# A change to a kernel

A Trainium2 kernel in raw Bass. Each change is traced through the code before it is run; then its result is given, and at the end why.

## The inputs

From the reference program:

~~~python
D_MODEL = 1024
BATCH = 1
SEQ = 512
DEPTH = 1
D_A = 512
HEAD_DIM_A = 128
N_HEADS_A = D_A // HEAD_DIM_A
CHUNK_A = 64
N_HEADS_B = 8
HEAD_DIM_B = 64
D_B = N_HEADS_B * HEAD_DIM_B
IDX_HEADS = 8
IDX_DIM = 64
TOPK_MAX = 256
Q_BLOCK = 128
N_BUCKETS = 32
MAX_DISTANCE = 128
ALPHA = (2 * DEPTH) ** 0.25
BETA = (8 * DEPTH) ** -0.25
LN_EPS = 1e-5
RMS_EPS = 1e-6
SPLITS = [D_A, D_A, D_A, D_A, D_B, D_B, D_B, D_B, IDX_HEADS * IDX_DIM, IDX_DIM, IDX_HEADS, D_MODEL, D_MODEL]
N_IN = sum(SPLITS)
kernel_name = "hgrn2_dsa_gated_hybrid_deepnorm"
_drawn_inputs = setup_inputs
def setup_inputs(seed: int = 0) -> dict:
    key = jax.random.key(seed)
    ks = jax.random.split(key, 12)
    f32 = jnp.float32
    x = jax.random.normal(ks[0], (BATCH, SEQ, D_MODEL), f32)
    w_in = jax.random.normal(ks[1], (DEPTH, D_MODEL, N_IN), f32) * D_MODEL ** -0.5
    b_in = jax.random.normal(ks[2], (DEPTH, N_IN), f32) * 0.02
    w_up_a = jax.random.normal(ks[3], (DEPTH, D_A, D_MODEL), f32) * (D_A ** -0.5) * BETA
    w_up_b = jax.random.normal(ks[4], (DEPTH, D_B, D_MODEL), f32) * (D_B ** -0.5) * BETA
    w_out = jax.random.normal(ks[5], (DEPTH, D_MODEL, D_MODEL), f32) * (D_MODEL ** -0.5) * BETA
    lb_logits = jax.random.normal(ks[6], (DEPTH, D_A), f32) * 0.5
    norm_a_g = 1.0 + 0.02 * jax.random.normal(ks[7], (DEPTH, D_A), f32)
    rel_bias = jax.random.normal(ks[8], (N_BUCKETS, N_HEADS_B), f32) * 0.5
    ln_g = 1.0 + 0.02 * jax.random.normal(ks[9], (DEPTH, D_MODEL), f32)
    ln_b = 0.02 * jax.random.normal(ks[10], (DEPTH, D_MODEL), f32)
    return {"x": x, "w_in": w_in, "b_in": b_in, "w_up_a": w_up_a, "w_up_b": w_up_b, "w_out": w_out,
            "lb_logits": lb_logits, "norm_a_g": norm_a_g, "rel_bias": rel_bias, "ln_g": ln_g, "ln_b": ln_b}
def setup_inputs(seed=0):
    import zlib
    import numpy as np
    out = dict(_drawn_inputs(seed))
    spreads = {}
    factors = {'b_in': 8.0,
     'w_up_b': 2.876,
     'norm_a_g': 8.0,
     'rel_bias': 8.0,
     'ln_g': 2.845,
     'ln_b': 2.92}
    for name, (base, spread) in spreads.items():
        noise = np.random.default_rng([zlib.crc32(name.encode()), seed]).standard_normal(out[name].shape)
        drawn = base * np.exp(spread * noise) if base else spread * noise
        out[name] = __import__('jax').numpy.asarray(drawn.astype(out[name].dtype))
    for name, factor in factors.items():
        out[name] = (out[name] * factor).astype(out[name].dtype)
    return out
~~~

## The kernel

This version passes the check below. Parts that the changes do not touch are left out, as marked.

~~~python
from contextlib import ExitStack
import numpy as np
import concourse.bass as bass
from concourse import mybir
F32 = mybir.dt.float32
F32R = mybir.dt.float32r
I32 = mybir.dt.int32
ALU = mybir.AluOpType
ACT = mybir.ActivationFunctionType
P = 128
D_MODEL, SEQ, DEPTH = 1024, 512, 1
D_A = D_B = 512
HEADS_A, HEADS_B, HEADS_I = 4, 8, 8
TOPK = min(256, SEQ // 4)
BUCKETS, MAX_DISTANCE = 32, 128
ALPHA = (2 * DEPTH) ** 0.25
LN_EPS, RMS_EPS = 1e-5, 1e-6
KT = D_MODEL // P
TB = SEQ // P
UW = 256
QSCALE = 64 ** -0.5
WSCALE = HEADS_I ** -0.5
NEG = -1e30
TAKEN = -3e38
F_FLOOR = -40.0
SEG = 64
NSEG = SEQ // SEG
LEVELS = (64, 32, 16, 8, 4, 2, 1)
UNITS = ["kiwi", "qi0", "qi1", "zb0", "zb1", "za0", "za1", "qb0", "kb0", "vb0", "qb1", "kb1", "vb1",
         "ia0", "ia1", "fa0", "qa0", "fa1", "qa1", "ga0", "ga1", "ga2", "ga3",
         "gb0", "gb1", "up0", "gb2", "up1", "gb3", "up2", "up3"]
NMAIN = len(UNITS)
NOUT = 4
NU = NMAIN + NOUT
COLUMNS = {"qa": 0, "fa": 512, "ia": 1024, "za": 1536, "qb": 2048, "kb": 2560, "vb": 3072, "zb": 3584,
           "qi": 4096, "ki": 4608, "wi": 4672, "ga": 4680, "gb": 5704}
WKI = 64 + HEADS_I
NPROJ = [sum(n != "kiwi" and not n.startswith("up") for n in UNITS[:u]) for u in range(NMAIN + 1)]
DOTS = [(b, h) for b in range(1, TB) for h in range(HEADS_I)]
ITEMS = [(b, 4 * g + h) for g in range(2) for b in range(TB) for h in range(4)]
GROUPS = [(g, b) for g in range(2) for b in range(TB)]
QK0 = len(DOTS)
TREE0 = QK0 + len(ITEMS)
N_CONSTS = 6
T5W = SEQ + P
TREE = [("diag", 0), ("diag", 1), ("lv", 0), ("128", 0), ("256", 0), ("256", 1),
        ("lv", 1), ("lv", 2), ("lv", 3), ("lv", 4), ("lv", 5), ("lv", 6)]
NTREE = len(TREE)
Q_DOTS = 4 * 3
Q_ITEM = [39 + i if i < 16 else 55 + 2 * (i - 16) // 3 for i in range(len(ITEMS))]
Q_GROUP = [Q_ITEM[4 * n + 3] + 4 for n in range(len(GROUPS))]
Q_PREP = (68, 78)
Q_TREE = (74, 83)
Q_MERGE = 4 * UNITS.index("gb0")
TURNS = sorted([(q + 1, 0, i) for i, q in enumerate(Q_ITEM)] + [(q, 1, n) for n, q in enumerate(Q_GROUP)])
TURNS = [t[1:] for t in TURNS]
ROUNDS = TOPK // 8
def topk_rounds():
    plan = {}
    for b, first, per in ((1, 18, 1.8), (2, 27, 1.8), (3, 36, 1.8)):
        for r in range(ROUNDS):
            plan.setdefault(first + int(r / per), []).append((b, r))
    return plan
def hybrid_kernel(nc, x_t, x_tok, w_units, w_kiwi, b_cols, b_ia, b_vb, lb_cols, g_cols, rel_bias,
                  ln_g, ln_b, one_hot, ident, causal, tree_masks, out):
    with ExitStack() as ctx:
        def sb(name, shape, dt=F32, stack=ctx):
            return stack.enter_context(nc.sbuf_tensor(name, shape, dt))
        def sem(name):
            return ctx.enter_context(nc.semaphore(name))
        x_hi, x_lo = (sb(n, [P, KT, SEQ], F32R) for n in ("x_hi", "x_lo"))
        w_raw = sb("w_raw", [P, 2, KT * UW])
        w_hi, w_lo = (sb(n, [P, 2, KT, UW], F32R) for n in ("w_hi", "w_lo"))
        id_sb = sb("id_sb", [P, P])
        causal_sb = sb("causal_sb", [P, P])
        ones_sb = sb("ones_sb", [P, P])
        masks_sb = sb("masks_sb", [P, len(LEVELS) - 2, 64], I32)
        bias = sb("bias", [P, 2 * NMAIN])
        bias_q = sb("bias_q", [P, 2 * NMAIN])
        bias_ia, bias_vb = sb("bias_ia", [P, D_A]), sb("bias_vb", [P, D_B])
        w_idx = sb("w_idx", [P, TB, HEADS_I])
        lb = sb("lb", [P, 7, HEADS_A])
        g_a = sb("g_a", [P, HEADS_A])
        eps = sb("eps", [P, 2])
        best8 = sb("best8", [P, 8])
        nmax = sb("nmax", [P, 2])
        prob_sum, prob_rcp = sb("prob_sum", [P, 2, 4]), sb("prob_rcp", [P, 2, 4])
        stats, aggr, rstd = sb("stats", [P, TB, 2, 6]), sb("aggr", [P, TB, 2]), sb("rstd", [P, TB, 2])
        z_a = sb("z_a", [P, HEADS_A, SEQ])
        z_b = sb("z_b", [P, HEADS_B // 2, SEQ])
        U1 = 78 * 1024 + 512
        with ExitStack() as s:
            k_hi2, k_lo2 = sb("k_hi2", [P, SEQ], F32R, s), sb("k_lo2", [P, SEQ], F32R, s)
            with ExitStack() as s2:
                q_hl = sb("q_hl", [P, HEADS_I, SEQ], F32R, s2)
            q_b, k_b = sb("q_b", [P, 4, SEQ], stack=s), sb("k_b", [P, 4, SEQ], stack=s)
            score = {b: sb(f"score{b}", [P, (b + 1) * P], stack=s) for b in range(1, TB)}
            wi_t = score[TB - 1][64:WKI, :]
            relus = sb("relus", [P, 2, SEQ], stack=s)
            v_b = sb("v_b", [P, TB, D_B], stack=s)
            t5 = sb("t5", [P, HEADS_B, SEQ], stack=s)
            pen = {b: sb(f"pen{b}", [P, (b + 1) * P], stack=s) for b in range(1, TB)}
            logit = sb("logit", [P, 2, SEQ], stack=s)
            prob = sb("prob", [P, 2, SEQ], stack=s)
            prob_t = sb("prob_t", [P, 2, SEQ], stack=s)
            o_tok = sb("o_tok", [P, 2, 4 * 64], stack=s)
        with ExitStack() as s:
            cum = sb("cum", [P, HEADS_A, SEQ], stack=s)
            q_a = sb("q_a", [P, HEADS_A, SEQ], stack=s)
            k_a = sb("k_a", [P, 2, SEQ], stack=s)
            q_r, k_l = sb("q_r", [P, 2, SEQ], stack=s), sb("k_l", [P, 2, SEQ], stack=s)
            dec = sb("dec", [P, 2, 2 * SEQ], stack=s)
            q_c = sb("q_c", [P, 2, 2, SEQ // 2], stack=s)
            k_c = sb("k_c", [P, 2, 2 * SEQ], stack=s)
            far = sb("far", [P, 4, 2, SEQ // 2], stack=s)
            far_f = sb("far_f", [P, 4, 2, 4], stack=s)
            att = sb("att", [P, 2, TB, SEQ], stack=s)
            reset = sb("reset", [P, SEQ], stack=s)
            far_g = sb("far_g", [P, 2, NSEG], stack=s)
            square = sb("square", [P, 2, SEQ], stack=s)
        with ExitStack() as s:
            o_hi, o_lo = (sb(n, [P, 8, SEQ], F32R, s) for n in ("o_hi", "o_lo"))
            m_hi, m_lo = (sb(n, [P, KT, SEQ], F32R, s) for n in ("m_hi", "m_lo"))
            g_b = sb("g_b", [P, 4, SEQ], stack=s)
            mix = sb("mix", [P, 2, SEQ], stack=s)
        with ExitStack() as s:
            y_sb = sb("y_sb", [P, TB, D_MODEL], stack=s)
        sb("over", [P, U1 // 4])
        with ExitStack() as s:
            v_a = sb("v_a", [P, TB, D_A], stack=s)
            gate_a = sb("gate_a", [P, KT, SEQ], stack=s)
        with ExitStack() as s:
            hot_sb, table = sb("hot_sb", [BUCKETS, T5W], stack=s), sb("table", [HEADS_B, T5W], stack=s)
            rel_sb = sb("rel_sb", [BUCKETS, HEADS_B], stack=s)
            sb("under", [P, 2048 - 2 * T5W - HEADS_B], stack=s)
            x_raw = sb("x_raw", [P, KT, SEQ], stack=s)
        with ExitStack() as s:
            ln_gb = sb("ln_gb", [P, 2, D_MODEL], stack=s)
            x_res = sb("x_res", [P, TB, D_MODEL], stack=s)
        ps = [ctx.enter_context(nc.psum_tensor(f"bank{i}", [P, 512], F32)) for i in range(8)]
        proj_bank, log_bank, turn_bank, out_bank = ps[0:2], ps[2:4], ps[4:6], ps[6:8]
        up_bank = log_bank + turn_bank
        y_bank = [out_bank + proj_bank, log_bank + turn_bank]
        t5_rep = nc.dram_tensor("t5_rep", [P, HEADS_B, T5W], F32).ap()
        x_in = [sem(f"x_in{k}") for k in range(KT)]
        w_in = [[sem(f"w_in{j}_{a}") for a in range(2)] for j in range(2)]
        early_in = sem("early_in")
        k_hi_done, q_hi_done, wi_done, kiwi_out, k_twice = (
            sem(n) for n in ("k_hi_done", "q_hi_done", "wi_done", "kiwi_out", "k_twice"))
        consts_in, table_in, rep_out, t5_in = sem("consts_in"), sem("table_in"), sem("rep_out"), sem("t5_in")
        ln_in = sem("ln_in")
        res_in = [sem(f"res_in{t}") for t in range(TB)]
        y_out = sem("y_out")
        table_full, table_done = sem("table_full"), sem("table_done")
        pool_set, bias_q_done = sem("pool_set"), sem("bias_q_done")
        lb_step, lb_exp, lb_log, dve_step = (sem(n) for n in ("lb_step", "lb_exp", "lb_log", "dve_step"))
        x_hi_done, x_lo_done = sem("x_hi_done"), sem("x_lo_done")
        hi_done, lo_done = sem("hi_done"), sem("lo_done")
        part_done = sem("part_done")
        proj_out = [sem(f"proj_out{j}") for j in range(2)]
        log_full, log_out = sem("log_full"), [sem(f"log_out{j}") for j in range(2)]
        turn_full, turn_out = sem("turn_full"), [sem(f"turn_out{j}") for j in range(2)]
        pv_done, recur_done = sem("pv_done"), sem("recur_done")
        out_out = [sem(f"out_out{j}") for j in range(2)]
        up_out = [sem(f"up_out{j}") for j in range(4)]
        w_idx_done, relu_used, pen_done = sem("w_idx_done"), sem("relu_used"), sem("pen_done")
        logit_pre, exp_done, rcp_done = sem("logit_pre"), sem("exp_done"), sem("rcp_done")
        z_sig, gate_a_done = sem("z_sig"), sem("gate_a_done")
        f_dve, f_act, cum_done, k_done = (sem(n) for n in ("forget_dve", "forget_act", "cum_done", "k_done"))
        seg_decay, rl_done, near_done = sem("seg_decay"), sem("rl_done"), sem("near_done")
        reset_set, far_f_step, far_f_done, far_done = (sem(n) for n in ("reset_set", "far_f_step", "far_f_done", "far_done"))
        dist_pool, dist_dve = sem("dist_pool"), sem("dist_dve")
        fac_done, qk_done = sem("fac_done"), sem("qk_done")
        sq_done, rms_done, branch_a = (sem(n) for n in ("sq_done", "rms_done", "branch_a"))
        o_hi_done, o_lo_done = sem("o_hi_done"), sem("o_lo_done")
# ... lines 176 to 179 left out
        def unit_width(u):
            return WKI if u < NMAIN and UNITS[u] == "kiwi" else UW
        def raw(u):
            w = unit_width(u)
            return w_raw[:, u % 2, 0:KT * w].rearrange("p (k n) -> p k n", k=KT)
        def split_target(u, over_x, ring):
            if NMAIN <= u < NMAIN + 2:
                c = (u - NMAIN) * UW
                return over_x[:, :, c:c + UW]
            return ring[:, u % 2, :, 0:unit_width(u)]
        def wait_split_target(eng, u):
            gb3, up2, up3 = (UNITS.index(n) for n in ("gb3", "up2", "up3"))
            last = {NMAIN: gb3, NMAIN + 1: gb3, NMAIN + 2: up2, NMAIN + 3: up3}.get(u, u - 2)
            if last >= 0:
                eng.wait_ge(part_done, 2 * last + (2 if last else 1))
        def wait_proj_out(eng, name, i):
            eng.wait_ge(proj_out[i], NPROJ[UNITS.index(name)] + 1)
        def wait_log_out(eng, idx):
            eng.wait_ge(log_out[idx % 2], idx // 2 + 1)
        def wait_turn_out(eng, idx):
            eng.wait_ge(turn_out[idx % 2], idx // 2 + 1)
        def item_turn(i):
            return TURNS.index((0, i))
        def group_turn(n):
            return TURNS.index((1, n))
        def wait_tree_out(eng, p):
            wait_log_out(eng, TREE0 + NTREE * (p + 1) - 2)
            wait_log_out(eng, TREE0 + NTREE * (p + 1) - 1)
        def wait_lvl_multiplied(eng, p, lv):
            eng.wait_ge(log_full, TREE0 + NTREE * p + TREE.index(("lv", lv)) + 1)
        def items_at(q):
            return [i for i in range(len(ITEMS)) if Q_ITEM[i] == q]
        def groups_at(q):
            return [n for n in range(len(GROUPS)) if Q_GROUP[n] == q]
        def rows(h):
            return slice(64 * (h % 2), 64 * (h % 2) + 64)
        def queries(b):
            return slice(b * P, b * P + P)
        def tree_at(q):
            return [(p, n) for p in range(2) for n in range(NTREE) if Q_TREE[p] + n // 2 == q]
        def flat(ap):
            return ap.rearrange("p a t -> p (a t)")
        def groups(tile, h):
            return tile.rearrange("p (n w) -> p n w", w=2 * h)
        def strided(base, dims):
            return bass.AP(base.tensor, base.offset, [list(base.ap[0])] + dims)
        def att_blocks(a, h=None):
            step = SEQ + P
            if h is None:
                return strided(att[:, a, 0, 0:P], [[step, TB], [1, P]])
            return strided(att[:, a, 0, h:P], [[step, TB], [2 * h, 64 // h], [1, h]])
        def z_part(n):
            return (z_b if n < 4 else z_a)[:, n % 4, :]
        def wait_dist(eng, p, lv):
            if lv % 2:
                eng.wait_ge(dist_dve, 3 * p + lv // 2 + 1)
            else:
                eng.wait_ge(dist_pool, 4 * p + lv // 2 + 1)
        def part_out_at(q):
            u, i = (q // 4 - 1, 1) if q % 4 == 0 else (q // 4, 0)
            if u < 0 or q % 2 or not UNITS[u][2:].isdigit():
                return None
            return UNITS[u][:2], 2 * int(UNITS[u][2]) + i
        def merged_at(q):
            part = part_out_at(q)
            return part[1] if part and part[0] == "up" else None
        def level_distance(engine, p, lv):
            h = LEVELS[lv]
            c = groups(flat(cum[:, 2 * p:2 * p + 2, :]), h)
            return engine.tensor_tensor(groups(dec[:, lv % 2, :], h), c,
                                        c[:, :, h - 1:h].broadcast_to([P, 2 * SEQ // (2 * h), 2 * h]), ALU.subtract)
        block = ctx.enter_context(nc.Block())
        @block.sync
        def _(sp):
            for k in range(KT):
                sp.dma_start(x_raw[:, k, :], x_t[:, k, :]).then_inc(x_in[k], 16)
            for u in range(1, NU):
                if u >= 2:
                    sp.wait_ge(lo_done, 4 * (u - 1))
                unit = w_units[u - 1]
                for a in range(2):
                    c = slice(a * KT // 2 * UW, (a + 1) * KT // 2 * UW)
                    sp.dma_start(w_raw[:, u % 2, c], unit[:, c]).then_inc(w_in[u % 2][a], 16)
                if u == 3:
                    sp.wait_ge(table_done, 2)
                    sp.dma_start(t5_rep.rearrange("p h d -> h p d"),
                                 table[:].unsqueeze(1).broadcast_to([HEADS_B, P, T5W])).then_inc(rep_out, 16)
                if u == 5:
                    sp.wait_ge(rep_out, 16)
                    skewed = bass.AP(t5_rep.tensor, t5_rep.offset + P - 1,
                                     [[HEADS_B * T5W - 1, P], [T5W, HEADS_B], [1, SEQ]])
                    sp.dma_start(t5[:], skewed).then_inc(t5_in, 16)
            sp.wait_ge(recur_done, HEADS_A)
            sp.dma_start(ln_gb[:, 0, :], ln_g.partition_broadcast(P)).then_inc(ln_in, 16)
            sp.dma_start(ln_gb[:, 1, :], ln_b.partition_broadcast(P)).then_inc(ln_in, 16)
            sp.wait_ge(mix_done, KT)
            for t in range(TB):
                sp.dma_start(x_res[:, t, :], x_tok[t]).then_inc(res_in[t], 16)
            for t in range(TB):
                for half in range(2):
                    c = slice(half * 512, half * 512 + 512)
                    sp.wait_ge(y_done, 2 * t + half + 1)
                    sp.dma_start(out[t][:, c], y_sb[:, t, c]).then_inc(y_out, 16)
            sp.wait_ge(y_out, 16 * 2 * TB)
        @block.tensor
        def _(pe):
            def split_product(dst, a_hi, a_lo, b_hi, b_lo, first, last):
                nc.tensor.matmul(dst, a_hi, b_hi, start=first, stop=False)
                nc.tensor.matmul(dst, a_hi, b_lo, start=False, stop=False)
                return nc.tensor.matmul(dst, a_lo, b_hi, start=False, stop=last)
            def wait_piece(u, k):
                if k % 2 == 0:
                    pe.wait_ge(lo_done, 4 * u + k // 2 + 1)
                if u == 0:
                    pe.wait_ge(x_lo_done, k + 1)
            def wait_bank(u, i):
                if u == 1 and i == 1:
                    pe.wait_ge(kiwi_out, 1)
                if NPROJ[u]:
                    pe.wait_ge(proj_out[i], NPROJ[u])
            def quarter_f(u, i, j):
                bank = proj_bank[1 if UNITS[u] == "kiwi" else i]
                if j == 0:
                    wait_bank(u, i)
                c = slice(i * P, min(i * P + P, unit_width(u)))
                for k in range(4 * j, 4 * j + 4):
                    if i == 0:
                        wait_piece(u, k)
                    mm = split_product(bank[0:c.stop - c.start, :], w_hi[:, u % 2, k, c], w_lo[:, u % 2, k, c],
                                       x_hi[:, k, :], x_lo[:, k, :], k == 0, k == KT - 1)
                if j == 1:
                    mm.then_inc(part_done, 1)
            def quarter_t(u, i, j):
                if j == 0:
                    wait_bank(u, i)
                tk = queries(2 * i + j)
                for k in range(KT):
                    if i == 0 and j == 0:
                        wait_piece(u, k)
                    mm = split_product(proj_bank[i][:, j * UW:(j + 1) * UW], x_hi[:, k, tk], x_lo[:, k, tk],
                                       w_hi[:, u % 2, k, :], w_lo[:, u % 2, k, :], k == 0, k == KT - 1)
                if j == 1:
                    mm.then_inc(part_done, 1)
            def turn_wi():
                pe.wait_ge(wi_done, 1)
                pe.wait_ge(early_in, 32)
                for t in range(TB):
                    mm = nc.tensor.transpose(turn_bank[0][:, t * HEADS_I:(t + 1) * HEADS_I], wi_t[:, queries(t)],
                                             id_sb[64:WKI, 64:WKI])
                mm.then_inc(part_done, 1)
            def quarter_up(u, i, j):
                fill = 2 * (2 * int(UNITS[u][2]) + i) + j
                if fill < 2:
                    wait_log_out(pe, TREE0 + 2 * NTREE - 2 + fill)
                    pe.wait_ge(o_hi_done, 2 * (j + 1))
                    pe.wait_ge(o_lo_done, 2 * (j + 1))
                elif fill < 4:
                    wait_turn_out(pe, len(TURNS) + HEADS_A - 4 + fill)
                else:
                    pe.wait_ge(up_out[fill % 4], fill // 4)
                c = slice(i * P, i * P + P)
                for k in range(4 * j, 4 * j + 4):
                    if i == 0:
                        wait_piece(u, k)
                    mm = split_product(up_bank[fill % 4][:], w_hi[:, u % 2, k, c], w_lo[:, u % 2, k, c],
                                       o_hi[:, k, :], o_lo[:, k, :], k % 4 == 0, k % 4 == 3)
                if j == 1:
                    mm.then_inc(part_done, 1)
            def log_slot(idx):
                if idx >= 2:
                    wait_log_out(pe, idx - 2)
                return log_bank[idx % 2]
            def dots(i):
                b, h = DOTS[i]
                dst = log_slot(i)
                if i == 0:
                    for name in ("qi0", "qi1"):
                        wait_proj_out(pe, name, 0)
                        wait_proj_out(pe, name, 1)
                    pe.wait_ge(k_twice, 2)
                n = (b + 1) * P
                nc.tensor.matmul(dst[:, 0:n], q_hl[:, h, queries(b)], k_hi2[:, 0:n], start=True, stop=False)
                nc.tensor.matmul(dst[:, 0:n], q_hl[rows(h), h, queries(b)], k_lo2[rows(h), 0:n],
                                 start=False, stop=True).then_inc(log_full, 1)
            def scores(i):
                b, h = ITEMS[i]
                dst = log_slot(QK0 + i)
                if b == 0 and h % 2 == 0:
                    wait_proj_out(pe, f"qb{h // 4}", h // 2 % 2)
                    wait_proj_out(pe, f"kb{h // 4}", h // 2 % 2)
                n = (b + 1) * P
                nc.tensor.matmul(dst[:, 0:n], q_b[rows(h), h // 2, queries(b)], k_b[rows(h), h // 2, 0:n],
                                 start=True, stop=True).then_inc(log_full, 1)
            def turn_probs(i):
                b, h = ITEMS[i]
                n = item_turn(i)
                pe.wait_ge(exp_done, i + 1)
                if n >= 2:
                    wait_turn_out(pe, n - 2)
                for c in range(b + 1):
                    mm = nc.tensor.transpose(turn_bank[n % 2][:, queries(c)], prob[:, i % 2, queries(c)], id_sb[:])
                mm.then_inc(turn_full, 1)
            def attend(i):
                b, h = ITEMS[i]
                n = i // 4
                wait_turn_out(pe, item_turn(i))
                if b == 0 and h % 4 == 0:
                    wait_proj_out(pe, f"vb{h // 4}", 0)
                    wait_proj_out(pe, f"vb{h // 4}", 1)
                if h % 4 == 0 and n >= 2:
                    pe.wait_ge(out_out[n % 2], n // 2)
                for c in range(b + 1):
                    mm = nc.tensor.matmul(out_bank[n % 2][:, h % 4 * 64:h % 4 * 64 + 64], prob_t[:, i % 2, queries(c)],
                                          v_b[:, c, h * 64:h * 64 + 64], start=(c == 0), stop=(c == b),
                                          skip_group_check=True)
                mm.then_inc(pv_done, 1)
            def turn_group(n):
                m = group_turn(n)
                pe.wait_ge(out_out[n % 2], n // 2 + 1)
                wait_turn_out(pe, m - 2)
                for c in range(2):
                    mm = nc.tensor.transpose(turn_bank[m % 2][:, queries(c)], o_tok[:, n % 2, queries(c)], id_sb[:])
                mm.then_inc(turn_full, 1)
            def tree(p, n):
                kind, m = TREE[n]
                idx = TREE0 + NTREE * p + n
                dst = log_slot(idx)
                if kind == "diag":
                    pe.wait_ge(k_done, 2 * (p + 1))
                    for t in range(TB):
                        mm = nc.tensor.matmul(dst[:, queries(t)], k_a[:, m, queries(t)],
                                              q_a[:, 2 * p + m, queries(t)], start=True, stop=True)
                elif kind == "lv":
                    if m == 0:
                        pe.wait_ge(near_done, 2 * p + 2)
                    else:
                        pe.wait_ge(qk_done, 2 * (6 * p + m))
                    for a in range(2):
                        for t in range(TB):
                            c = (a * TB + t) * 64
                            if m == 0:
                                parts = ((k_l[:, a, t * P:t * P + 64], q_r[:, a, t * P + 64:t * P + P], 0, 0),)
                            else:
                                key = k_c[:, (m - 1) % 2, a * SEQ + t * P:a * SEQ + t * P + P]
                                query = q_c[:, (m - 1) % 2, a, t * 64:t * 64 + 64]
                                parts = ((key, query, 0, 0),)
                                if m == 1:
                                    parts = ((key[:, 0:32], query[:, 0:32], 0, 0),
                                             (key[:, 64:96], query[:, 32:64], 64, 32))
                            for keys, later, row, col in parts:
                                mm = nc.tensor.matmul(dst[row:row + keys.shape[-1], c + col:c + col + later.shape[-1]],
                                                      keys, later, start=True, stop=True)
                elif kind == "128":
                    pe.wait_ge(far_done, 6 * p + 4)
                    for a in range(2):
                        for t in range(2):
                            mm = nc.tensor.matmul(dst[:, queries(2 * a + t)], far[:, 0, a, queries(t)],
                                                  far[:, 1, a, queries(t)], start=True, stop=True)
                else:
                    pe.wait_ge(far_done, 6 * p + 6)
                    for t in range(2):
                        mm = nc.tensor.matmul(dst[:, t * 256:t * 256 + 256], far[:, 2, m, queries(t)],
                                              far[:, 3, m, :], start=True, stop=True)
                mm.then_inc(log_full, 1)
            def recur(h):
                bank = out_bank[h % 2]
                pe.wait_ge(out_out[h % 2], len(GROUPS) // 2 + h // 2)
                wait_tree_out(pe, h // 2)
                if h == 0:
                    wait_proj_out(pe, "ia1", 0)
                    wait_proj_out(pe, "ia1", 1)
                for s in range(TB):
                    mm = nc.tensor.matmul(bank[:, s * P:SEQ], v_a[:, s, queries(h)], att[:, h % 2, s, s * P:SEQ],
                                          start=(s == 0), stop=(s == TB - 1), skip_group_check=True)
                mm.then_inc(recur_done, 1)
            def mean_square(h):
                i = len(TURNS) + h
                pe.wait_ge(sq_done, h + 1)
                wait_turn_out(pe, i - 2)
                nc.tensor.matmul(turn_bank[i % 2][:], ones_sb[:], square[:, h % 2, :], start=True,
                                 stop=True).then_inc(turn_full, 1)
            def side(q):
                if q == 4:
                    turn_wi()
                for i in range(2 * (q - Q_DOTS), 2 * (q - Q_DOTS) + 2):
                    if 0 <= i < len(DOTS):
                        dots(i)
                for i in items_at(q - 1):
                    turn_probs(i)
                for n in groups_at(q):
                    turn_group(n)
                for i in items_at(q):
                    scores(i)
                for i in items_at(q - 2):
                    attend(i)
                for p, n in tree_at(q):
                    tree(p, n)
                for h in range(HEADS_A):
                    if q == Q_TREE[h // 2] + 7:
                        recur(h)
                    if q == Q_TREE[h // 2] + 8:
                        mean_square(h)
            def t5_table():
                pe.wait_ge(table_in, 32)
                pe.wait_ge(w_idx_done, 1)
                for c in range(2):
                    mm = nc.tensor.matmul(turn_bank[c][0:HEADS_B, 0:T5W // 2], rel_sb[:],
                                          hot_sb[:, c * T5W // 2:(c + 1) * T5W // 2], start=True, stop=True)
                mm.then_inc(table_full, 1)
            for u, name in enumerate(UNITS):
                for q in range(4):
                    i, j = q // 2, q % 2
                    if name.startswith("up"):
                        quarter_up(u, i, j)
                    elif name[:2] in ("vb", "ia"):
                        quarter_t(u, i, j)
                    elif name != "kiwi" or i == 0:
                        quarter_f(u, i, j)
                    if (u, q) == (1, 3):
                        t5_table()
                        pe.wait_ge(pool_set, 1)
                    side(4 * u + q)
            for half in range(2):
                pe.wait_ge(lo_done, 4 * (NMAIN + 2 * half + 2))
                for t in range(TB):
                    bank = y_bank[half][t]
                    if half == 0 and t < 2:
                        pe.wait_ge(out_out[t], len(GROUPS) // 2 + 2)
                    elif half == 0:
                        pe.wait_ge(proj_out[t - 2], NPROJ[NMAIN])
                    else:
                        pe.wait_ge(up_out[t], 2 * KT // 4)
                    for k in range(KT):
                        if half == 0 and t == 0:
                            pe.wait_ge(m_lo_done, k + 1)
                        m = m_hi[:, k, queries(t)], m_lo[:, k, queries(t)]
                        if half == 0:
                            mm = split_product(bank[:], *m, x_hi[:, k, :], x_lo[:, k, :], k == 0, k == KT - 1)
                        else:
                            mm = split_product(bank[:].rearrange("p (s n) -> p s n", s=2), *m,
                                               w_hi[:, :, k, :], w_lo[:, :, k, :], k == 0, k == KT - 1)
                    mm.then_inc(y_full, 1)
        @block.scalar
        def _(act):
            def round_tiles(u, k):
                nc.scalar.activation(split_target(u, x_hi, w_hi)[:, k, :], raw(u)[:, k, :],
                                     ACT.Copy).then_inc(hi_done, 1)
            def split_hi(u, a):
                if u == 0:
                    act.wait_ge(w_in[0][0], 16)
                else:
                    act.wait_ge(w_in[u % 2][a], 16 * (u // 2 + (a == 0 or u % 2)))
                if a == 0:
                    wait_split_target(act, u)
                round_tiles(u, slice(4 * a, 4 * a + 4))
            def leave_bank(u, i):
                name = UNITS[u]
                kind = name[:2]
                if kind in ("vb", "ia", "up") or (name == "kiwi" and i == 1):
                    return
                act.wait_ge(part_done, 2 * u + i + 1)
                tile = 0 if name == "kiwi" else 2 * int(name[2]) + i
                c = 2 * u + i
                func, b_col, scale = ACT.Identity, bias[:, c:c + 1], 1.0
                if kind == "ki":
                    nc.scalar.activation(k_hi2[0:64, :], proj_bank[1][0:64, :], ACT.Identity,
                                         bias=bias[0:64, c:c + 1]).then_inc(k_hi_done, 1)
                    nc.scalar.activation(wi_t, proj_bank[1][64:WKI, :], ACT.Identity,
                                         bias=bias[64:WKI, c:c + 1]).then_inc(wi_done, 1)
                    nc.scalar.preload_act_table_set("sigmoid_and_others")
                    return
                elif kind == "qi":
                    for h in (2 * tile, 2 * tile + 1):
                        nc.scalar.activation(q_hl[rows(h), h, :], proj_bank[i][rows(h), :], ACT.Identity,
                                             bias=bias[rows(h), c:c + 1]).then_inc(q_hi_done, 1)
                    return
                elif kind == "qb":
                    dst, b_col, scale = q_b[:, tile, :], bias_q[:, c:c + 1], QSCALE
                    act.wait_ge(bias_q_done, 1)
                elif kind == "kb":
                    dst = k_b[:, tile, :]
                elif kind in ("zb", "za"):
                    n = 2 * (u - UNITS.index("zb0")) + i
                    if n == 0:
                        act.wait_ge(x_lo_done, KT)
                    nc.scalar.activation(gate_a[:, n, :], proj_bank[i][:], ACT.Sigmoid, bias=b_col).then_inc(z_sig, 1)
                    return
                elif kind in ("fa", "qa"):
                    dst = (cum if kind == "fa" else q_a)[:, tile, :]
                    if name == "fa0" and i == 0:
                        act.wait_ge(pen_done, TB - 1)
                elif kind == "ga":
                    dst = gate_a[:, tile, :]
                    if tile == 0:
                        wait_proj_out(act, "za1", 0)
                        wait_proj_out(act, "za1", 1)
                else:
                    dst, func = g_b[:, tile % 4, :], ACT.Sigmoid
                    if tile == 0:
                        act.wait_ge(branch_a, HEADS_A)
                    elif tile >= 4:
                        act.wait_ge(mix_done, tile - 3)
                nc.scalar.activation(dst, proj_bank[i][:], func, bias=b_col, scale=scale).then_inc(proj_out[i], 1)
            def relu(i):
                b, h = DOTS[i]
                act.wait_ge(log_full, i + 1)
                if i >= 2:
                    act.wait_ge(relu_used, i - 1)
                n = (b + 1) * P
                nc.scalar.activation(relus[:, i % 2, 0:n], log_bank[i % 2][:, 0:n], ACT.Relu,
                                     scale=QSCALE).then_inc(log_out[i % 2], 1)
            def softmax_exp(i):
                b, h = ITEMS[i]
                wait_log_out(act, QK0 + i)
                if i >= 2:
                    act.wait_ge(turn_full, item_turn(i - 2) + 1)
                if i >= 8:
                    act.wait_ge(rcp_done, i // 4 - 1)
                n = (b + 1) * P
                nc.scalar.activation(prob[:, i % 2, 0:n], logit[:, i % 2, 0:n], ACT.Exp,
                                     bias=nmax[:, i % 2:i % 2 + 1], scale=-1.0,
                                     accum_out=prob_sum[:, i // 4 % 2, h % 4:h % 4 + 1]).then_inc(exp_done, 1)
# ... lines 602 to 627 left out
            def near_factors(p):
                act.wait_ge(cum_done, 2 * (p + 1))
                cp = cum[:, 2 * p:2 * p + 2, :]
                if p:
                    act.wait_ge(far_f_done, p)
                    wait_lvl_multiplied(act, 0, 0)
                    act.wait_ge(far_done, 6)
                nc.scalar.activation(far_g[:], cp[:, :, SEG - 1::SEG], ACT.Exp).then_inc(seg_decay, 1)
                nc.scalar.activation(q_r[:], cp, ACT.Exp).then_inc(rl_done, 1)
                wait_dist(act, p, 0)
                nc.scalar.activation(flat(k_l[:]), dec[:, 0, :], ACT.Exp).then_inc(rl_done, 1)
            def level_factors(p, lv):
                wait_dist(act, p, lv)
                h = LEVELS[lv]
                v = groups(dec[:, lv % 2, :], h)
                nc.scalar.activation(v[:, :, h:2 * h], v[:, :, h:2 * h], ACT.Exp).then_inc(fac_done, 1)
                nc.scalar.activation(v[:, :, 0:h], v[:, :, 0:h], ACT.Exp, scale=-1.0).then_inc(fac_done, 1)
# ... lines 645 to 662 left out
            def squares(h):
                act.wait_ge(recur_done, h + 1)
                if h >= 2:
                    act.wait_ge(branch_a, h - 1)
                nc.scalar.activation(square[:, h % 2, :], out_bank[h % 2][:], ACT.Square).then_inc(sq_done, 1)
            def inverse_rms(h):
                i = len(TURNS) + h
                act.wait_ge(turn_full, i + 1)
                nc.scalar.activation(square[:, h % 2, :], turn_bank[i % 2][:], ACT.Ln,
                                     bias=eps[:, 0:1]).then_inc(turn_out[i % 2], 1)
                wait_turn_out(act, i)
                nc.scalar.activation(square[:, h % 2, :], square[:, h % 2, :], ACT.Exp,
                                     scale=-0.5).then_inc(rms_done, 1)
            def round_merged(m):
                act.wait_ge(mix_done, m + 1)
                nc.scalar.activation(m_hi[:, m, :], mix[:, m % 2, :], ACT.Copy).then_inc(m_hi_done, 1)
            def side(q):
                for i in range(2 * (q - Q_DOTS), 2 * (q - Q_DOTS) + 2):
                    if 0 <= i < len(DOTS):
                        relu(i)
                for i in items_at(q):
                    softmax_exp(i)
                for p, n in tree_at(q + 1):
# ... lines 686 to 711 left out
            act.dma_start(hot_sb[:], one_hot).then_inc(table_in, 16)
            for dst, src in ((lb[:, 0, :], lb_cols), (g_a[:], g_cols), (causal_sb[:], causal), (masks_sb[:], tree_masks),
                             (bias_ia[:], b_ia.partition_broadcast(P)), (bias_vb[:], b_vb.partition_broadcast(P))):
                act.dma_start(dst, src).then_inc(consts_in, 16)
            split_hi(1, 0)
            split_hi(1, 1)
            act.wait_ge(pool_set, 1)
            act.wait_ge(early_in, 32)
            for q in range(4 * NMAIN):
# ... lines 721 to 727 left out
                elif u >= NMAIN - 2:
                    split_hi(u + 2 + (u == NMAIN - 1), j - 2)
                if q == Q_ITEM[0] - 2:
                    nc.scalar.preload_act_table_set("natural_log_exp_and_others")
                    act.wait_ge(lb_step, 1)
# ... lines 733 to 760 left out
        def _(dve):
            steps = [0]
            def link(ins):
                steps[0] += 1
                ins.then_inc(dve_step, 1)
                dve.wait_ge(dve_step, steps[0])
            def split_x(k):
                dve.wait_ge(x_in[k], 16)
                nc.vector.tensor_copy(x_hi[:, k, :], x_raw[:, k, :]).then_inc(x_hi_done, 1)
                dve.wait_ge(x_hi_done, k + 1)
                nc.vector.tensor_tensor(x_lo[:, k, :], x_raw[:, k, :], x_hi[:, k, :].bitcast(F32),
                                        ALU.subtract).then_inc(x_lo_done, 1)
            def lower_bound():
                nc.vector.tensor_tensor(lb[:, 1, :], lb[:, 0, :], lb[:, 0, :], ALU.subtract).then_inc(lb_step, 1)
                dve.wait_ge(lb_exp, 1)
                nc.vector.reciprocal(lb[:, 3, :], lb[:, 2, :]).then_inc(lb_step, 1)
                dve.wait_ge(lb_step, 2)
                nc.vector.tensor_tensor(lb[:, 4, :], lb[:, 2, :], lb[:, 3, :], ALU.mult).then_inc(lb_step, 1)
                dve.wait_ge(lb_step, 3)
                nc.vector.tensor_tensor(lb[:, 5, :], lb[:, 4, :], lb[:, 4, :], ALU.subtract).then_inc(lb_step, 1)
                dve.wait_ge(lb_step, 4)
            def leave_bank(u, i):
                name = UNITS[u]
                kind = name[:2]
                if name == "kiwi" and i == 0:
                    dve.wait_ge(k_hi_done, 1)
                    dve.wait_ge(wi_done, 1)
                    nc.vector.scalar_tensor_tensor(out=k_lo2[0:64, :], in0=proj_bank[1][0:64, :],
                                                   scalar=bias[0:64, 2 * u:2 * u + 1], in1=k_hi2[0:64, :].bitcast(F32),
                                                   op0=ALU.add, op1=ALU.subtract).then_inc(kiwi_out, 1)
                elif kind == "qi":
                    c = 2 * u + i
                    for h in (4 * int(name[2]) + 2 * i, 4 * int(name[2]) + 2 * i + 1):
                        dve.wait_ge(q_hi_done, h + 1)
                        ins = nc.vector.scalar_tensor_tensor(
                            out=q_hl[rows(h + 1), h, :], in0=proj_bank[i][rows(h), :], scalar=bias[rows(h), c:c + 1],
                            in1=q_hl[rows(h), h, :].bitcast(F32), op0=ALU.add, op1=ALU.subtract)
                    ins.then_inc(proj_out[i], 1)
                elif kind in ("vb", "ia"):
# ... lines 800 to 814 left out
                elif name == "kiwi" and i == 1:
# ... lines 816 to 819 left out
                    dve.wait_ge(kiwi_out, 1)
                    nc.vector.tensor_copy(k_lo2[64:P, :], k_lo2[0:64, :]).then_inc(k_twice, 1)
                    nc.vector.tensor_copy(k_hi2[64:P, :], k_hi2[0:64, :]).then_inc(k_twice, 1)
            def add_score(i):
# ... lines 824 to 841 left out
            def topk_round(b, r):
                link(nc.vector.max(best8[:], score[b][:]))
                link(nc.vector.match_replace(score[b][:], best8[:], score[b][:], TAKEN))
                if r == ROUNDS - 1:
                    nc.vector.tensor_scalar(pen[b][:], score[b][:], TAKEN, NEG, ALU.not_equal,
                                            ALU.mult).then_inc(pen_done, 1)
            def move_probs(i):
                b, h = ITEMS[i]
                m = item_turn(i)
                dve.wait_ge(turn_full, m + 1)
                if i >= 2:
                    dve.wait_ge(pv_done, i - 1)
                n = (b + 1) * P
                nc.vector.tensor_copy(prob_t[:, i % 2, 0:n], turn_bank[m % 2][:, 0:n]).then_inc(turn_out[m % 2], 1)
            def logits(i):
                b, h = ITEMS[i]
                dve.wait_ge(log_full, QK0 + i + 1)
                dve.wait_ge(logit_pre, i + 1)
                if i >= 2:
                    dve.wait_ge(exp_done, i - 1)
                n = (b + 1) * P
                lg = logit[:, i % 2, 0:n]
                nc.vector.tensor_tensor_reduce(out=lg, in0=log_bank[i % 2][:, 0:n], in1=lg, scale=-1.0, scalar=3e38,
                                               op0=ALU.add, op1=ALU.min,
                                               accum_out=nmax[:, i % 2:i % 2 + 1]).then_inc(log_out[i % 2], 1)
            def divide_group(n):
                dve.wait_ge(exp_done, 4 * n + 4)
                if n >= 2:
                    dve.wait_ge(out_out[n % 2], n // 2)
                    dve.wait_ge(turn_full, group_turn(n - 2) + 1)
                nc.vector.reciprocal(prob_rcp[:, n % 2, :], prob_sum[:, n % 2, :]).then_inc(rcp_done, 1)
                dve.wait_ge(rcp_done, n + 1)
                dve.wait_ge(pv_done, 4 * n + 4)
                nc.vector.tensor_tensor(o_tok[:, n % 2, :].rearrange("p (h d) -> p h d", h=4),
                                        out_bank[n % 2][:, 0:256].rearrange("p (h d) -> p h d", h=4),
                                        prob_rcp[:, n % 2, :].unsqueeze(2).broadcast_to([P, 4, 64]),
                                        ALU.mult).then_inc(out_out[n % 2], 1)
            def gate_group(n):
                g, b = GROUPS[n]
                m = group_turn(n)
                dve.wait_ge(turn_full, m + 1)
                if n == 0:
                    for name in ("zb0", "zb1"):
                        wait_proj_out(dve, name, 0)
                        wait_proj_out(dve, name, 1)
                z = z_b[:, 2 * g:2 * g + 2, queries(b)]
                nc.vector.tensor_tensor(z, turn_bank[m % 2][:, 0:256].rearrange("p (c t) -> p c t", c=2), z,
                                        ALU.mult).then_inc(turn_out[m % 2], 1)
            def forget(p, n):
                f = flat(cum[:, 2 * p:2 * p + 2, :])
                if n == 0:
                    if p == 0:
                        dve.wait_ge(pv_done, len(ITEMS))
                    else:
                        dve.wait_ge(qk_done, 12)
# ... lines 897 to 918 left out
            def near_products(p):
                dve.wait_ge(rl_done, 2 * p + 2)
                dve.wait_ge(k_done, 2 * (p + 1))
                nc.vector.tensor_tensor(q_r[:], q_r[:], q_a[:, 2 * p:2 * p + 2, :], ALU.mult).then_inc(near_done, 1)
                nc.vector.tensor_tensor(k_l[:], k_l[:], k_a[:], ALU.mult).then_inc(near_done, 1)
# ... lines 924 to 940 left out
            def distance(p, lv):
                if lv > 1:
                    dve.wait_ge(qk_done, 2 * (6 * p + lv - 2))
                level_distance(nc.vector, p, lv).then_inc(dist_dve, 1)
# ... lines 945 to 990 left out
            def link_level(p, lv):
                wait_log_out(dve, TREE0 + NTREE * p + TREE.index(("lv", lv - 1)))
            def gate_branch_a(h):
                dve.wait_ge(rms_done, h + 1)
                for name in ("za0", "za1"):
                    wait_proj_out(dve, name, 0)
                    wait_proj_out(dve, name, 1)
                root = square[:, h % 2, :]
                nc.vector.tensor_tensor(root, out_bank[h % 2][:], root, ALU.mult).then_inc(out_out[h % 2], 1)
                dve.wait_ge(out_out[h % 2], len(GROUPS) // 2 + h // 2 + 1)
                nc.vector.scalar_tensor_tensor(out=z_a[:, h, :], in0=root, scalar=g_a[:, h:h + 1], in1=z_a[:, h, :],
                                               op0=ALU.mult, op1=ALU.mult).then_inc(branch_a, 1)
            def split_branches(j):
                z = z_a if j < 2 else z_b
                dve.wait_ge(branch_a, HEADS_A)
                dve.wait_ge(o_hi_done, j + 1)
                nc.vector.tensor_tensor(flat(o_lo[:, 2 * j:2 * j + 2, :]), flat(z[:, 2 * j % 4:2 * j % 4 + 2, :]),
                                        flat(o_hi[:, 2 * j:2 * j + 2, :]).bitcast(F32),
                                        ALU.subtract).then_inc(o_lo_done, 1)
# ... lines 1010 to 1027 left out
            def residual(t, half):
                c = slice(half * 512, half * 512 + 512)
                dve.wait_ge(y_full, TB * half + t + 1)
                dve.wait_ge(res_in[t], 16)
                link(nc.vector.scalar_tensor_tensor(out=y_sb[:, t, c], in0=x_res[:, t, c], scalar=ALPHA,
                                                    in1=y_bank[half][t][:], op0=ALU.mult, op1=ALU.add))
                link(nc.vector.bn_stats(stats[:, t, half, :], y_sb[:, t, c]))
            def side(q):
# ... lines 1036 to 1040 left out
                for i in range(2 * (q - Q_DOTS), 2 * (q - Q_DOTS) + 2):
                    if 0 <= i < len(DOTS):
                        add_score(i)
                for n in groups_at(q):
                    divide_group(n)
                for i in items_at(q - 1):
                    move_probs(i)
                for n in groups_at(q):
                    gate_group(n)
                for i in items_at(q):
                    logits(i)
                for b, r in rounds.get(q, ()):
# ... lines 1053 to 1092 left out
            for q in range(4 * NMAIN):
                side(q)
                if q == Q_ITEM[0] - 3:
                    lower_bound()
                if q == 7:
# ... lines 1098 to 1117 left out
        def _(pool):
# ... lines 1119 to 1121 left out
            def split_lo(u, j):
                pool.wait_ge(hi_done, 2 * u + j // 2 + 1)
                k = slice(2 * j, 2 * j + 2)
                nc.gpsimd.tensor_tensor(split_target(u, x_lo, w_lo)[:, k, :], raw(u)[:, k, :],
                                        split_target(u, x_hi, w_hi)[:, k, :].bitcast(F32),
                                        ALU.subtract).then_inc(lo_done, 1)
            def bias_and_penalty(i):
                b, h = ITEMS[i]
                if i == 0:
                    pool.wait_ge(t5_in, 16)
# ... lines 1132 to 1139 left out
            def make_reset():
                pool.wait_ge(pv_done, len(ITEMS))
                nc.gpsimd.memset(far_f[:], 1.0)
                nc.gpsimd.memset(reset[:], 1.0).then_inc(reset_set, 1)
                pool.wait_ge(reset_set, 1)
                nc.gpsimd.memset(reset[:, 0:SEQ:SEG], 0.0).then_inc(reset_set, 1)
            def end_distance(p):
                pool.wait_ge(cum_done, 2 * (p + 1))
                c = flat(cum[:, 2 * p:2 * p + 2, :]).rearrange("p (s t) -> p s t", t=SEG)
                nc.gpsimd.tensor_tensor(dec[:, 0, :].rearrange("p (s t) -> p s t", t=SEG),
                                        c[:, :, SEG - 1:SEG].broadcast_to([P, 2 * NSEG, SEG]), c,
                                        ALU.subtract).then_inc(dist_pool, 1)
            def far_factors(p):
# ... lines 1153 to 1156 left out
                g = far_g
                for dst, src in ((far_f[:, 0, :, 0:4:2], g[:, :, 1:8:4]), (far_f[:, 1, :, 1:4:2], g[:, :, 2:8:4]),
                                 (far_f[:, 2, :, 2:3], g[:, :, 3:4]), (far_f[:, 3, :, 1:2], g[:, :, 4:5])):
                    n += 1
                    nc.gpsimd.tensor_copy(dst, src).then_inc(far_f_step, 1)
                for dst, x, y in ((far_f[:, 2, :, 1:2], far_f[:, 2, :, 2:3], g[:, :, 2:3]),
                                  (far_f[:, 3, :, 2:3], far_f[:, 3, :, 1:2], g[:, :, 5:6]),
                                  (far_f[:, 2, :, 0:1], far_f[:, 2, :, 1:2], g[:, :, 1:2])):
                    pool.wait_ge(far_f_step, n)
                    n += 1
                    nc.gpsimd.tensor_tensor(dst, x, y, ALU.mult).then_inc(far_f_step, 1)
                pool.wait_ge(far_f_step, n)
                nc.gpsimd.tensor_tensor(far_f[:, 3, :, 3:4], far_f[:, 3, :, 2:3], g[:, :, 6:7],
                                        ALU.mult).then_inc(far_f_done, 1)
            def distance(p, lv):
                if lv == 2:
                    pool.wait_ge(rl_done, 2 * p + 2)
                else:
                    pool.wait_ge(qk_done, 2 * (6 * p + lv - 2))
                level_distance(nc.gpsimd, p, lv).then_inc(dist_pool, 1)
            def side(q):
                j = q % 4
                u = q // 4 + 1
                if u >= 2:
                    for piece in ((0,), (1, 2), (3,), ())[j]:
                        split_lo(u, piece)
                if q == Q_ITEM[0] - 1:
                    bias_and_penalty(0)
                    bias_and_penalty(1)
                for i in items_at(q):
                    if i + 2 < len(ITEMS):
                        bias_and_penalty(i + 2)
                if q == Q_PREP[0] - 1:
# ... lines 1190 to 1209 left out
def t5_one_hot():
    d = np.arange(SEQ - 1, -1, -1)
    exact = BUCKETS // 2
    large = exact + (np.log(np.maximum(d, 1).astype(np.float32) / np.float32(exact))
                     / np.float32(np.log(MAX_DISTANCE / exact)) * (BUCKETS - exact)).astype(np.int32)
    bucket = np.where(d < exact, d, np.minimum(large, BUCKETS - 1))
    hot = np.zeros((BUCKETS, T5W), np.float32)
    hot[bucket, np.arange(SEQ)] = 1.0
    return hot
def tree_level_masks():
    key, n = np.arange(P)[:, None], np.arange(64)[None, :]
    return np.stack([(key // (2 * h) == n // h) & (key % (2 * h) < h) for h in LEVELS[2:]], 1).astype(np.int32)
def kernel(**inputs):
# ... lines 1223 to 1226 left out
    def unit(rows_by_tile):
        return rows_by_tile.reshape(KT, P, -1).transpose(1, 0, 2).reshape(P, -1)
# ... lines 1229 to 1256 left out
    args = [nc.dram_tensor(f"in_{k}", v.shape, mybir.dt.from_np(v.dtype), kind="ExternalInput").ap()
            for k, v in arrays.items()]
    out = nc.dram_tensor("out_0", (TB, P, D_MODEL), F32, kind="ExternalOutput").ap()
# ... lines 1260 to 1263 left out
~~~

## The check

Each version is built for the chip and then run in the instruction-level simulator with its race detector on. The run must end, and the outputs must be finite and agree with the reference within bounds. A version can fail by a data race, a semaphore race, a deadlock, NaN or inf, wrong values, a read of memory that it has not written, or a refusal by the build. The simulator fills memory that was never written with NaN and refuses most reads of bytes that still belong to an earlier tile.

## Change 1, to the kernel above

~~~diff
--- before.py
+++ after.py
@@ -47,7 +47,7 @@
         ("lv", 1), ("lv", 2), ("lv", 3), ("lv", 4), ("lv", 5), ("lv", 6)]
 NTREE = len(TREE)
 Q_DOTS = 4 * 3
-Q_ITEM = [39 + i if i < 16 else 55 + 2 * (i - 16) // 3 for i in range(len(ITEMS))]
+Q_ITEM = [39 + 2 * (i // 2) if i < 16 else 55 + 4 * ((i - 16) // 2) // 3 for i in range(len(ITEMS))]
 Q_GROUP = [Q_ITEM[4 * n + 3] + 4 for n in range(len(GROUPS))]
 Q_PREP = (68, 78)
 Q_TREE = (74, 83)
@@ -359,7 +359,7 @@
                     pe.wait_ge(k_twice, 2)
                 n = (b + 1) * P
                 nc.tensor.matmul(dst[:, 0:n], q_hl[:, h, queries(b)], k_hi2[:, 0:n], start=True, stop=False)
-                nc.tensor.matmul(dst[:, 0:n], q_hl[rows(h), h, queries(b)], k_lo2[rows(h), 0:n],
+                nc.tensor.matmul(dst[:, 0:n], q_hl[:, h, queries(b)], k_lo2[:, 0:n],
                                  start=False, stop=True).then_inc(log_full, 1)
             def scores(i):
                 b, h = ITEMS[i]
@@ -464,14 +464,14 @@
                 for i in range(2 * (q - Q_DOTS), 2 * (q - Q_DOTS) + 2):
                     if 0 <= i < len(DOTS):
                         dots(i)
+                for i in items_at(q - 2):
+                    attend(i)
                 for i in items_at(q - 1):
                     turn_probs(i)
                 for n in groups_at(q):
                     turn_group(n)
                 for i in items_at(q):
                     scores(i)
-                for i in items_at(q - 2):
-                    attend(i)
                 for p, n in tree_at(q):
                     tree(p, n)
                 for h in range(HEADS_A):
~~~

### Trace

1. Hunks.
 - Hunk 1 changes `Q_ITEM`, so `Q_GROUP`, `TURNS` and every `items_at`/`groups_at` slot move on all engines.
 - Hunk 2 makes the second matmul of `dots` contract all 128 rows of `q_hl` and `k_lo2`, where it used 64.
 - Hunk 3 issues `attend` (reads `prob_t`, writes `out_bank`) ahead of `turn_probs`, `turn_group` and `scores`.

2. New numbers for `Q_ITEM`.
 - Items 0,1 get 39; 2,3 get 41; and so on to 14,15 at 53. Then 16,17: 55; 18,19: 56; 20,21: 57; 22,23: 59; 24,25: 60; 26,27: 61; 28,29: 63; 30,31: 64.
 - `Q_GROUP` = 45, 49, 53, 57, 60, 63, 65, 68.
 - `Q_ITEM[0]` stays 39, so slots derived from it stay.
 - `TURNS` keeps 40 entries. Samples: item 16 is turn 19, items 18 and 19 are 21 and 22, group 3 is 23, items 30 and 31 are 36 and 37, group 6 is 38, group 7 is 39.

3. Hunk 2: are the extra rows written, and is the sum right?
 - `q_hl[rows(h), h]` holds the high part and `q_hl[rows(h + 1), h]` the low part; the first matmul already reads all of it.
 - `k_lo2[64:P, :]` is copied from `k_lo2[0:64, :]` with `k_twice`, and `dots(0)` has `pe.wait_ge(k_twice, 2)`.
 - The result is (q_hi+q_lo)·k_hi + (q_hi+q_lo)·k_lo. It gains only the tiny low·low term, which belongs to the exact product. Both operands remain F32R on the same 128 partitions.

4. First pair, q=39.
 - PE issues `scores(0)` and `scores(1)`: log indices 24 and 25, needing 22 and 23 drained by earlier relus. Head 1 shares the q/k tile that head 0 waited for.
 - DVE `logits(0)`, `logits(1)` need `logit_pre` 1 and 2, produced at Pool slot 38. ACT exps follow.
 - At q=40 PE turns both (turns 0 and 1) and DVE moves both. At q=41 `attend(0)` and `attend(1)` wait for those moves, which precede on DVE.
 - No engine waits on a later slot here.

5. Densest stretch, q=55 to 57: can adjacent pairs lock up?
 - Slot 56: turns 19, 20 need exps 16, 17 from slot 55. Moves 16, 17 need `pv_done` 15 and 16, attends 14 and 15 at slot 55. `scores(18)` needs `logits(16)`.
 - Slot 57 on PE: `attend(16)`, `attend(17)`, turns 21 and 22, then group 3 as turn 23. Move 18 needs `pv_done` 17 and move 19 needs 18; hunk 3 puts both attends first.
 - `turn_group(3)` needs `divide_group(3)`, first among these DVE calls, and turn 21 drained by move 18. `divide_group(3)` needs `pv_done` 16, met at slot 55.
 - DVE then gates turn 23 and runs logits 20 and 21. `exp(20)` needs `rcp_done` 4, from that divide. The chain advances.

6. Last dense slot, q=65.
 - PE does attends 28 and 29, turns 36, 37, 38. Attend 28 needs `out_out[1]` at 3, from `divide_group(5)` at 63.
 - `divide_group(6)` needs `pv_done` 28: attend 27 ran at 63. Group turn 38 needs move 30, which needs `pv_done` 29, already issued.
 - DVE drains 36, 37, 38 in turn order, so the parity counters match `wait_turn_out`.

7. Could paired items overwrite live slots?
 - `prob_t[i%2]` is held by `pv_done >= i-1`; `prob[i%2]` by `turn_full` of item i-2; `nmax` by `exp_done >= i-1` in `logits`; `o_tok` by `turn_full` of group n-2; `prob_sum` by `rcp_done`. All count items, turns or groups, not slots.
 - `attend` moved forward still carries `wait_turn_out(pe, item_turn(i))` and the `out_out` wait.

8. Overlay: `q_a` tiles 0,1 share bytes with `q_b` tiles 2,3.
 - ACT writes `q_a` tile 0 after `part_done` 33, raised by PE at slot 65. The last scores are at 64. The Trainium skill's TensorE page says matmuls complete in program order, so the reads are over. `cum` tiles 2,3 come at unit 17, later still.

9. Penalties and tail.
 - `TOPK` is 128, so `ROUNDS` is 16 and the last round of b=3 falls at 36+8=44; item 12 is at 51.
 - `bias_and_penalty` and `forget` are partly left out; the printed `pv_done` 32 wait meets attend 31 at slot 66, before slot 68. Pool asks for bias i+2 only beside item i, after that item's exp can run.
 - `mean_square(0)` is turn 40 and waits for turn 38, consistent with the unchanged length.

10. Weighing: no fault found. The riskiest new access is `k_lo2[64:P]` read for even heads, closed by `pe.wait_ge(k_twice, 2)`; the riskiest order is slot 57, closed by attends preceding turns. The forecast is a pass, with small doubt from unseen side code.

Verdict before the run: it passes the check (chance of passing: 90 in 100).

### Result

The version passed the check. It also gave the right result on a Trainium2 chip.

## Why change 1 passed

A near version deadlocked:

~~~text
DeadlockException: Deadlock detected!
simulate(): machine quiescent with 30 timeline(s) still parked — deadlock:
  core 0 I-112: parked on SemWait { wait: SyncWait { sync_type: semaphore, id: 139, ant_name: Some("lo_done"), wait_mode: sem_ge_imm, wait_value: Some(64), wait_reg: None }, receive_overhead_ns: 0 }
  core 0 I-1416: parked on SemWait { wait: SyncWait { sync_type: semaphore, id: 148, ant_name: Some("turn_out1"), wait_mode: sem_ge_imm, wait_value: Some(11), wait_reg: None }, receive_overhead_ns: 29 }
[cut]
~~~

From that version to this one:

~~~diff
--- before.py
+++ after.py
@@ -465,4 +465,6 @@
                     if 0 <= i < len(DOTS):
                         dots(i)
+                for i in items_at(q - 2):
+                    attend(i)
                 for i in items_at(q - 1):
                     turn_probs(i)
@@ -471,6 +473,4 @@
                 for i in items_at(q):
                     scores(i)
-                for i in items_at(q - 2):
-                    attend(i)
                 for p, n in tree_at(q):
                     tree(p, n)
~~~

The easiest place to break is slot 57 on PE. Turns 21 and 22 (items 18, 19) and group 3 as turn 23 share it with `attend(16)` and `attend(17)`.

`turn_group(3)` runs `wait_turn_out(pe, m - 2)`, so turn 21 must be drained: `turn_out[1]` at 21//2+1 = 11. `move_probs(18)` does that on DVE, after `dve.wait_ge(pv_done, i - 1)`, a value of 17. Only `attend(16)` raises the count from 16 to 17. The moved loop `for i in items_at(q - 2): attend(i)` now stands ahead of the turns. Its own needs are met from earlier slots, among them moves 16 and 17 at slot 56, and `out_out[0]` at 2 from `divide_group(2)` at slot 53.

In the near version that loop came after `turn_group` and `scores`. PE then held at `turn_group(3)` while the attend that DVE needed sat behind it. The message prints `turn_out1` with wait value 11 at I-1416, very likely this wait. The parked `lo_done` 64 at I-112 is likely SP's load of unit 17, a consequence.

Slot 65 has the same shape: group 6 as turn 38 waits for move 30, which needs `pv_done` 29 from `attend(28)`. That second hold in the near version was not run. The deciding rule, one instruction order per engine queue plus these counts, comes from the code and is borne out by the message.

The trace in hindsight. The forecast was right. Step 5 decided it: it walked slot 57 and found that move 18 needs `pv_done` 17, with both attends put first; step 6 did the same for slot 65. Recounted: turns 19 to 23 and 36 to 39, `rcp_done` 4, `out_out[1]` at 3, `part_done` 33 at slot 65 and 16 rounds ending at slot 44 all hold. Only step 1 said too much: not every slot moves, since the even items below 16, items 16 to 18 and group 5, among others, keep theirs; nothing later rested on it. Step 9 and the `logit_pre` timing in step 4 rested partly on `bias_and_penalty`, whose body is partly left out. The result settles those doubts, and the wider F32R contraction, for this run; the chip run also gave the right values.

To carry over. When items are paired into one slot of a software pipeline, follow each two-deep buffer's wait around both queues, and check that the consumer freeing the older buffer is issued before any instruction on its own queue that waits, through another engine, for that buffer's refill.
